# Prompt attention: causal trimming of the score and weight-times-value matmuls, and an exchange of the "ms" and "od" buffers in the decode attention

A Trainium2 kernel in Tile, reviewed for correctness before it was run.

## The reference

~~~python
import math, functools
import jax, jax.numpy as jnp
from jax import lax
import numpy as np
D_MODEL = 1024
BATCH = 1
SEQ = 1024
DEPTH = 2
DEC_BATCH = 8
DEC_SEQ = 4
PAST_LEN = 1024
PAGE_SIZE = 128
N_BRANCH = 4
BRANCH_W = D_MODEL // 2
POOL_WINDOWS = (2, 4, 8, 16)
POOL_GROUPS = len(POOL_WINDOWS)
POOL_GC = BRANCH_W // POOL_GROUPS
POOL_BUF = max(POOL_WINDOWS) - 1
SCONV_K = 3
CCONV_K = 31
HEAD_DK = 64
HEAD_DV = 2 * HEAD_DK
N_HEADS = BRANCH_W // HEAD_DV
ATTN_SCALE = HEAD_DK ** -0.5
ROPE_THETA = 10000.0
Q_BLOCK = 128
EPS = 1e-6
IN_SIZES = (BRANCH_W, 3 * BRANCH_W, 2 * BRANCH_W, N_HEADS * 2 * HEAD_DK, N_HEADS * 2 * HEAD_DK, N_HEADS * HEAD_DV, N_BRANCH * BRANCH_W, N_BRANCH * D_MODEL)
N_IN = sum(IN_SIZES)
kernel_name = 'hybrid_pool_conv_diffattn_step'
def _split(t, sizes):
    out, o = [], 0
    for s in sizes:
        out.append(t[..., o:o + s])
        o += s
    return out
def _rms(x, g):
    xf = x.astype(jnp.float32)
    y = xf * lax.rsqrt(jnp.mean(xf * xf, axis=-1, keepdims=True) + EPS)
    return (y * g.astype(jnp.float32)).astype(x.dtype)
def _layernorm(x, g, b):
    xf = x.astype(jnp.float32)
    mu = jnp.mean(xf, axis=-1, keepdims=True)
    xc = xf - mu
    y = xc * lax.rsqrt(jnp.mean(xc * xc, axis=-1, keepdims=True) + EPS)
    return (y * g.astype(jnp.float32) + b.astype(jnp.float32)).astype(x.dtype)
def _rope(t, pos):
    half = HEAD_DK // 2
    inv = jnp.power(ROPE_THETA, -jnp.arange(half, dtype=jnp.float32) / half)
    ang = pos.astype(jnp.float32)[:, None] * inv[None, :]
    cos = jnp.cos(ang)[None, :, None, None, :]
    sin = jnp.sin(ang)[None, :, None, None, :]
    tf = t.astype(jnp.float32)
    t1, t2 = tf[..., :half], tf[..., half:]
    return jnp.concatenate([t1 * cos - t2 * sin, t2 * cos + t1 * sin], axis=-1).astype(t.dtype)
def _causal_dwconv(u, prefix, w):
    k_w, ch = w.shape
    uu = jnp.concatenate([prefix.astype(u.dtype), u], axis=1)
    out = lax.conv_general_dilated(uu, w[:, None, :].astype(u.dtype), window_strides=(1,), padding='VALID',
                                   dimension_numbers=('NWC', 'WIO', 'NWC'), feature_group_count=ch)
    return out, uu[:, uu.shape[1] - (k_w - 1):]
def _pool_mixer(u, prefix, pos, w_pool, pool_scale):
    b, s, w_ch = u.shape
    uu = jnp.concatenate([prefix.astype(u.dtype), u], axis=1)
    cs = jnp.cumsum(uu.astype(jnp.float32), axis=1)
    cs = jnp.concatenate([jnp.zeros((b, 1, w_ch), jnp.float32), cs], axis=1)
    end = cs[:, POOL_BUF + 1:]
    means = []
    for g, win in enumerate(POOL_WINDOWS):
        sl = slice(g * POOL_GC, (g + 1) * POOL_GC)
        start = cs[:, POOL_BUF + 1 - win:POOL_BUF + 1 - win + s, sl]
        cnt = jnp.minimum(win, pos + 1).astype(jnp.float32)[None, :, None]
        means.append((end[..., sl] - start) / cnt)
    mean = jnp.stack(means, axis=2)
    d = (mean - u.reshape(b, s, POOL_GROUPS, POOL_GC).astype(jnp.float32)).astype(u.dtype)
    y = jnp.einsum('bsgc,gce->bsge', d, w_pool).reshape(b, s, w_ch) * pool_scale
    return y, uu[:, uu.shape[1] - POOL_BUF:]
def _diff_weights(s, lam):
    p = jax.nn.softmax(s, axis=-1)
    return p[:, :, 0] - lam * p[:, :, 1]
def _attend_prompt(q, k, v, lam):
    b, s = q.shape[:2]
    nb = s // Q_BLOCK
    qb = jnp.moveaxis(q.reshape(b, nb, Q_BLOCK, N_HEADS, 2, HEAD_DK), 1, 0)
    kpos = jnp.arange(s)
    def block(args):
        qi, bi = args
        sc = jnp.einsum('bqhjd,bkhjd->bhjqk', qi, k).astype(jnp.float32) * ATTN_SCALE
        qpos = bi * Q_BLOCK + jnp.arange(Q_BLOCK)
        sc = jnp.where(kpos[None, :] <= qpos[:, None], sc, -jnp.inf)
        wts = _diff_weights(sc, lam).astype(v.dtype)
        return jnp.einsum('bhqk,bkhe->bqhe', wts, v)
    o = lax.map(block, (qb, jnp.arange(nb)))
    return jnp.moveaxis(o, 0, 1).reshape(b, s, N_HEADS, HEAD_DV)
def _attend_sample(q, k, v, lam, k_past, v_past):
    t = q.shape[1]
    p_len = k_past.shape[1]
    s_past = jnp.einsum('bqhjd,bkhjd->bhjqk', q, k_past).astype(jnp.float32) * ATTN_SCALE
    s_new = jnp.einsum('bqhjd,bkhjd->bhjqk', q, k).astype(jnp.float32) * ATTN_SCALE
    causal = jnp.tril(jnp.ones((t, t), dtype=bool))
    sc = jnp.concatenate([s_past, jnp.where(causal, s_new, -jnp.inf)], axis=-1)
    wts = _diff_weights(sc, lam).astype(v.dtype)
    return (jnp.einsum('bhqk,bkhe->bqhe', wts[..., :p_len], v_past)
            + jnp.einsum('bhqk,bkhe->bqhe', wts[..., p_len:], v))
def _layer(x, c, pos, pool_pre, sconv_pre, cconv_pre, attend, lam_init,
           w_ada, b_ada, g_pre, g_post, w_in, w_pool, pool_scale, w_sconv, w_cconv,
           b_cconv, g_cnorm, b_cnorm, lambda_qk, g_subln, w_branch, w_o):
    b, s, _ = x.shape
    mod = jax.nn.silu(c) @ w_ada + b_ada
    shift, scale, gate = jnp.split(mod, 3, axis=-1)
    h = _rms(x, g_pre) * (1.0 + scale[:, None]) + shift[:, None]
    u_a, bch, glu, q, k, v, mgate, mrg = _split(h @ w_in, IN_SIZES)
    y_a, pool_new = _pool_mixer(u_a, pool_pre, pos, w_pool, pool_scale)
    b_g, c_g, h_b = _split(bch, (BRANCH_W, BRANCH_W, BRANCH_W))
    conv_b, sconv_new = _causal_dwconv(c_g * h_b, sconv_pre, w_sconv)
    y_b = b_g * conv_b
    val, gl = _split(glu, (BRANCH_W, BRANCH_W))
    conv_c, cconv_new = _causal_dwconv(val * jax.nn.sigmoid(gl), cconv_pre, w_cconv)
    y_c = jax.nn.silu(_layernorm(conv_c + b_cconv, g_cnorm, b_cnorm))
    q = _rope(q.reshape(b, s, N_HEADS, 2, HEAD_DK), pos)
    k = _rope(k.reshape(b, s, N_HEADS, 2, HEAD_DK), pos)
    v = v.reshape(b, s, N_HEADS, HEAD_DV)
    lq = lambda_qk.astype(jnp.float32)
    lam = jnp.exp(jnp.sum(lq[0] * lq[1])) - jnp.exp(jnp.sum(lq[2] * lq[3])) + lam_init
    o = _rms(attend(q, k, v, lam), g_subln) * (1.0 - lam_init)
    y_d = o.reshape(b, s, BRANCH_W)
    ys = jnp.stack([y_a, y_b, y_c, y_d], axis=2) * jax.nn.silu(mgate.reshape(b, s, N_BRANCH, BRANCH_W))
    br = jnp.einsum('bsnw,nwd->bsnd', ys, w_branch)
    merged = jnp.sum(jax.nn.sigmoid(mrg.reshape(b, s, N_BRANCH, D_MODEL)) * br, axis=2)
    out = _rms(merged @ w_o, g_post)
    return x + gate[:, None] * out, k, v, pool_new, sconv_new, cconv_new
def setup_inputs(seed: int = 0) -> dict:
    key = jax.random.key(seed)
    ks = iter(jax.random.split(key, 32))
    def nrm(shape, sc):
        return jax.random.normal(next(ks), shape, jnp.float32) * sc
    n_pages = PAST_LEN // PAGE_SIZE
    n_used = DEC_BATCH * n_pages
    n_pool = n_used + n_used // 4
    page_table = jax.random.permutation(next(ks), n_pool)[:n_used].reshape(DEC_BATCH, n_pages).astype(jnp.int32)
    return {
        'x_prompt': nrm((BATCH, SEQ, D_MODEL), 1.0),
        'x_sample': nrm((DEC_BATCH, DEC_SEQ, D_MODEL), 1.0),
        'cache_k': nrm((DEPTH, n_pool, PAGE_SIZE, N_HEADS, 2, HEAD_DK), 1.0),
        'cache_v': nrm((DEPTH, n_pool, PAGE_SIZE, N_HEADS, HEAD_DV), 1.0),
        'page_table': page_table,
        'state_pool': nrm((DEPTH, DEC_BATCH, POOL_BUF, BRANCH_W), 1.0),
        'state_sconv': nrm((DEPTH, DEC_BATCH, SCONV_K - 1, BRANCH_W), 1.0),
        'state_cconv': nrm((DEPTH, DEC_BATCH, CCONV_K - 1, BRANCH_W), 0.5),
        'c_prompt': nrm((BATCH, D_MODEL), 1.0),
        'c_sample': nrm((DEC_BATCH, D_MODEL), 1.0),
        'w_ada': nrm((DEPTH, D_MODEL, 3 * D_MODEL), 0.5 * D_MODEL ** -0.5),
        'b_ada': nrm((DEPTH, 3 * D_MODEL), 0.01),
        'g_pre': 1.0 + nrm((DEPTH, D_MODEL), 0.05),
        'g_post': 1.0 + nrm((DEPTH, D_MODEL), 0.05),
        'w_in': nrm((DEPTH, D_MODEL, N_IN), D_MODEL ** -0.5),
        'w_pool': nrm((DEPTH, POOL_GROUPS, POOL_GC, POOL_GC), POOL_GC ** -0.5),
        'pool_scale': 1.0 + nrm((DEPTH, BRANCH_W), 0.1),
        'w_sconv': nrm((DEPTH, SCONV_K, BRANCH_W), SCONV_K ** -0.5),
        'w_cconv': nrm((DEPTH, CCONV_K, BRANCH_W), CCONV_K ** -0.5),
        'b_cconv': nrm((DEPTH, BRANCH_W), 0.01),
        'g_cnorm': 1.0 + nrm((DEPTH, BRANCH_W), 0.05),
        'b_cnorm': nrm((DEPTH, BRANCH_W), 0.01),
        'lambda_qk': nrm((DEPTH, 4, HEAD_DK), 0.1),
        'g_subln': 1.0 + nrm((DEPTH, HEAD_DV), 0.05),
        'w_branch': nrm((DEPTH, N_BRANCH, BRANCH_W, D_MODEL), BRANCH_W ** -0.5),
        'w_o': nrm((DEPTH, D_MODEL, D_MODEL), D_MODEL ** -0.5),
    }
def reference(x_prompt, x_sample, cache_k, cache_v, page_table, state_pool, state_sconv, state_cconv,
              c_prompt, c_sample, w_ada, b_ada, g_pre, g_post, w_in, w_pool, pool_scale, w_sconv,
              w_cconv, b_cconv, g_cnorm, b_cnorm, lambda_qk, g_subln, w_branch, w_o):
    bp, sp = x_prompt.shape[:2]
    db, ds = x_sample.shape[:2]
    past = page_table.shape[1] * cache_k.shape[2]
    pos_p = jnp.arange(sp)
    pos_s = past + jnp.arange(ds)
    z_pool = jnp.zeros((bp, POOL_BUF, BRANCH_W), x_prompt.dtype)
    z_sconv = jnp.zeros((bp, SCONV_K - 1, BRANCH_W), x_prompt.dtype)
    z_cconv = jnp.zeros((bp, CCONV_K - 1, BRANCH_W), x_prompt.dtype)
    xp, xs = x_prompt, x_sample
    new_p = ([], [], [], [], [])
    new_s = ([], [], [], [], [])
    for l in range(DEPTH):
        lam_init = 0.8 - 0.6 * math.exp(-0.3 * l)
        wl = (w_ada[l], b_ada[l], g_pre[l], g_post[l], w_in[l], w_pool[l], pool_scale[l], w_sconv[l],
              w_cconv[l], b_cconv[l], g_cnorm[l], b_cnorm[l], lambda_qk[l], g_subln[l], w_branch[l], w_o[l])
        xp, kp, vp, pp, scp, ccp = _layer(xp, c_prompt, pos_p, z_pool, z_sconv, z_cconv,
                                          _attend_prompt, lam_init, *wl)
        k_past = cache_k[l, page_table].reshape(db, past, N_HEADS, 2, HEAD_DK)
        v_past = cache_v[l, page_table].reshape(db, past, N_HEADS, HEAD_DV)
        attend_s = functools.partial(_attend_sample, k_past=k_past, v_past=v_past)
        xs, ks_, vs_, ps, scs, ccs = _layer(xs, c_sample, pos_s, state_pool[l], state_sconv[l], state_cconv[l],
                                            attend_s, lam_init, *wl)
        for lst, t in zip(new_p, (kp, vp, pp, scp, ccp)):
            lst.append(t)
        for lst, t in zip(new_s, (ks_, vs_, ps, scs, ccs)):
            lst.append(t)
    k_prompt, v_prompt, pool_prompt, sconv_prompt, cconv_prompt = [jnp.stack(t) for t in new_p]
    k_sample, v_sample, pool_sample, sconv_sample, cconv_sample = [jnp.stack(t) for t in new_s]
    return (xp, xs, k_prompt, v_prompt, pool_prompt, sconv_prompt, cconv_prompt,
            k_sample, v_sample, pool_sample, sconv_sample, cconv_sample)
_drawn_inputs = setup_inputs
def setup_inputs(seed=0):
    import zlib
    import numpy as np
    out = dict(_drawn_inputs(seed))
    spreads = {}
    factors = {'g_post': 2.696,
     'b_cconv': 8.0,
     'g_cnorm': 6.752,
     'b_cnorm': 59.437,
     'lambda_qk': 7.467,
     'g_subln': 6.191,
     'pool_scale': 4.757}
    for name, (base, spread) in spreads.items():
        noise = np.random.default_rng([zlib.crc32(name.encode()), seed]).standard_normal(out[name].shape)
        drawn = base * np.exp(spread * noise) if base else spread * noise
        out[name] = __import__('jax').numpy.asarray(drawn.astype(out[name].dtype))
    for name, factor in factors.items():
        out[name] = (out[name] * factor).astype(out[name].dtype)
    return out
~~~

## The kernel before

This version passed the check below.

Parts that the change does not touch are left out, as marked.

~~~python
import math
from collections import deque
from contextlib import ExitStack
import concourse.bass as bass
import concourse.tile as tile
from concourse import mybir
from concourse._compat import with_exitstack
F32 = mybir.dt.float32
F32R = mybir.dt.float32r
BF16 = mybir.dt.bfloat16
I32 = mybir.dt.int32
AF = mybir.ActivationFunctionType
ALU = mybir.AluOpType
AX = mybir.AxisListType
P = 128
D = 1024
SEQ = 1024
DEPTH = 2
NB = 8
NT = 4
NS = NB * NT
T = SEQ + NS
TB = T // 3
NPR = SEQ - 2 * TB
KC = D // P
HD = 64
NH = 4
PAST = 1024
PAGE = 128
NPG = PAST // PAGE
NPOOL = NB * NPG + NB * NPG // 4
EPS = 1e-6
NEG = -1e30
NREG = 48
NWA = 8
HALVES = range(4), range(4, 8)
DI = (4, 2)
DY = ((14, 4), (6, 4))
GST = True
NOSYNC = mybir.DependencyInfo(mybir.DependencyClass.NoSync, mybir.DependencyReason.SCHED_ONLY)
O_A, O_B, O_C, O_HB = 0, 512, 1024, 1536
O_VAL, O_GL = 2048, 2560
O_Q, O_K, O_V = 3072, 3584, 4096
O_MG, O_MRG = 4608, 6656
BR_A, BR_B, BR_C, BR_D = 0, 1, 2, 3
MERGE_ORDER = (BR_A, BR_B, BR_D, BR_C)
# ... lines 47 to 63 left out
UNITS = layer_units()
NU = len(UNITS)
assert len(set(UNITS)) == NU == 108
VEC = {}
# ... lines 68 to 72 left out
NVEC = _o
CST = {}
# ... lines 75 to 78 left out
NCST = _o
@with_exitstack
def step_kernel(ctx, tc, xT, wst, wada, kc, vc, ptab, stp, sts, stc, cT, vecs, wpool, lamqk, cst, rope,
# ... lines 82 to 85 left out
    class Pool:
        def __init__(self, name, side=None, bufs=1, **kw):
            self.g = tc.tile_pool(name=name, bufs=bufs, side=side, **kw)
            self.p = self.g.__enter__()
        def __call__(self, tag, *dims, rows=P, bufs=None, dt=F32):
            return self.p.tile([rows, *dims], dt, tag=tag, name=f"{tag}_t", bufs=bufs)
        def close(self):
            self.g.__exit__(None, None, None)
    LEFT, RIGHT = "left", "right"
# ... lines 95 to 105 left out
    GG = const("GG", KC, 9)
# ... lines 107 to 110 left out
    pt = const.p.tile([1, NB * NPG], I32, tag="pt", name="pt_t")
# ... lines 112 to 120 left out
    def mm():
# ... lines 122 to 125 left out
        return psA("mm", 512)[:, 0:TB]
    def ms(n=512):
        return psA("ms", 512)[:, 0:n]
    def cv(name, l, i=0, n=1):
        o, _ = VEC[name]
# ... lines 131 to 135 left out
    class Ring:
# ... lines 137 to 141 left out
        def add(self, src):
            self.q.append(src)
            self.fin.append(False)
            return len(self.q) - 1
        def load(self, t):
            self.queue.dma_start(out=t, in_=self.q[self.nd])
            self.st[self.nd] = t
            self.nd += 1
        def pump(self, upto, eng=None, load=True):
            while True:
                while load and self.nd < min(len(self.q), self.ns + self.nst):
                    if isinstance(self.q[self.nd], tuple):
                        self.nd += 1
                    else:
                        self.load(self.pool("wst", 1024, bufs=self.nst))
                i = self.ns
                if i >= self.nd or i > upto:
                    return
                if i not in self.dest:
                    if len(self.own) >= self.nhl and not self.fin[self.own[-self.nhl]]:
                        return
                    self.own.append(i)
                hi, lo = self.dest.get(i) or [self.pool(n, 1024, bufs=self.nhl) for n in ("whi", "wlo")]
                if isinstance(self.q[i], tuple):
                    for t, src in zip((hi, lo), self.q[i]):
                        self.queue.dma_start(out=t, in_=src)
                else:
                    st = self.st.pop(i)
                    sc.activation(out=R(hi), in_=st, func=AF.Copy)
                    (eng or ve).tensor_tensor(out=R(lo), in0=st, in1=hi, op=ALU.subtract)
                self.hl[i] = (hi, lo)
                self.ns += 1
        def get(self, i):
# ... lines 175 to 180 left out
    NST, NHL = 2, 3
    rmain = Ring(wp, NST, NHL)
    last_mm = [None]
    def pace(inst, on=None):
        on = on or last_mm[0]
        if on is not None:
            tc.add_manual_dep(inst.ins, on.ins.name, NOSYNC, reason="pacing")
    def gemm(out, pairs, first=True, last=True, hook=None, on=None):
        n = len(pairs)
        for i, (lh, rh) in enumerate(pairs):
            last_mm[0] = m = te.matmul(out=out, lhsT=R(lh), rhs=R(rh), start=first and i == 0, stop=last and i == n - 1)
            if on and i == 0:
                pace(m, on)
            if hook and i % 8 == 7 and i < n - 1:
                hook()
    def three(wh, wl, xh, xl, ks, c0, n):
        c = slice(c0, c0 + n)
        return [(w[:, k], x[:, k, c]) for w, x in ((wh, xh), (wl, xh), (wh, xl)) for k in ks]
    side, fill, later, nxt = deque(), deque(), deque(), deque()
# ... lines 200 to 242 left out
    def ada_close(l, n, acc, m18):
        pb = ms().rearrange("p (a b) -> p a b", b=P)
        sc.activation(out=m18, in_=acc, func=AF.Copy)
        for j in range(4):
# ... lines 247 to 264 left out
    def npr(b):
        return TB if b < 2 else NPR
    def two(t):
        return [t[:, 0], t[:, 1]]
    def rstd_of(x, scale, parts, yt, pb=None):
        n = x.shape[-1]
        y, t = yt
        pb = ms(n) if pb is None else pb
        if parts:
            hi, lo = parts
            sc.activation(out=R(hi), in_=x, func=AF.Copy, scale=scale)
            ve.scalar_tensor_tensor(out=R(lo), in0=x, scalar=scale, in1=hi, op0=ALU.mult, op1=ALU.subtract)
            for i in range(2):
                te.matmul(out=pb, lhsT=R(ones), rhs=R(parts[i]), start=i == 0, stop=i == 1)
        else:
            te.matmul(out=pb, lhsT=ones, rhs=x, start=True, stop=True)
            ve.tensor_scalar(out=pb, in0=pb, scalar1=scale, scalar2=None, op0=ALU.mult)
# ... lines 282 to 286 left out
    def sumsq(x, t, acc):
        for i in range(2):
            k = slice(4 * i, 4 * i + 4)
            o = t[:, k] if t.shape[1] == KC else t
            sc.activation(out=o, in_=x[:, k], func=AF.Square)
            ve.tensor_reduce(out=acc[:, i], in_=o.rearrange("p k n -> p n k"), axis=AX.X, op=ALU.add)
# ... lines 293 to 341 left out
    def layer(l, pos, hh, hl, begun, psB):
# ... lines 343 to 345 left out
        def drive(units, sides=1, fills=(0,), order=None, begun={}):
            items = order or [(u, b) for u in range(len(units)) for b in range(3)]
            for n, (u, b) in enumerate(items):
                key, ev = units[u]
                i = pos[key]
                wh, wl = weights(i)
                pb, ks = (begun[u, b], HALVES[1]) if (u, b) in begun else (mm(), range(KC))
                gemm(pb, three(wh, wl, hh[b], hl[b], ks, 0, TB), first=(u, b) not in begun, hook=step_side if sides else None)
                ev(b, pb)
                after_item()
# ... lines 356 to 362 left out
        qp_ = Pool(f"qp{l}", LEFT, reuse_waits="tile")
        ep = Pool(f"ep{l}", RIGHT, reuse_waits="tile")
        knew, qsv = ep("knew", NH, NS), ep("qsv", NH, NS)
        vnew, gds = ep("vnew", NH, P, rows=NS), ep("gds", NH, NS)
        wn, fin, qf = ep("wn", P), ep("fin", 64), ep("qf", 64)
        for t, n in (("rop", 4 * TB), ("tbb", T), ("vcm", T)):
            qp_(t, n)
        cosT, sinT = qp_("cos", T), qp_("sin", T)
        qs, ks = [qp_(f"q{j}", SEQ) for j in range(2)], [qp_(f"k{j}", SEQ) for j in range(2)]
        kl = qp_("kl", SEQ)
        vh, vl = qp_("vh", 8, P), qp_("vl", 8, P)
        gdt = {}
        sp.dma_start(out=cosT, in_=rope[0])
        sp.dma_start(out=sinT, in_=rope[1])
        def ev_rope(h, is_k):
            st = {}
            def ev(b, pb):
                if b == 0:
                    t = qp_("rop", 4 * TB) if is_k or h else qp_("tbb", T)
                    st["t"] = t.rearrange("p (a b) -> p a b", b=TB)
                sw, rr = st["t"][:, 2 + b % (2 if is_k or h else 1)], st["t"][:, b % 2]
                c = slice(b * TB, (b + 1) * TB)
                for g in range(4):
                    sc.activation(out=sw[32 * (g ^ 1):32 * (g ^ 1) + 32], in_=pb[32 * g:32 * g + 32], func=AF.Copy)
# ... lines 387 to 389 left out
                n = npr(b)
                cp = slice(b * TB, b * TB + n)
                for j in range(2):
                    r, o = slice(64 * j, 64 * j + 64), slice(64 - 64 * j, 128 - 64 * j)
                    d = (ks if is_k else qs)[j][:, cp]
                    sc.activation(out=R(d[r]), in_=rr[r, :n], func=AF.Copy)
                    if is_k:
                        gp.tensor_copy(out=R(d[o]), in_=rr[r, :n])
                    ve.tensor_tensor(out=R(kl[r, cp] if is_k else d[o]), in0=rr[r, :n], in1=d[r], op=ALU.subtract)
                if is_k:
                    gp.dma_start(out=k_o[l, h, :, c], in_=rr)
                if b == 2:
                    sc.activation(out=(knew if is_k else qsv)[:, h], in_=rr[:, n:], func=AF.Copy)
                    kqdone[h] += 1
            return ev
        def ev_v(h):
            st = {}
            def tr(t0, t1):
                def f():
                    vcm = st["t"]
                    pb = ms().rearrange("p (a b) -> p a b", b=P)
                    n = t1 - t0
                    for t in range(t0, t1):
                        te.transpose(out=pb[:, t - t0], in_=vcm[:, t * P:(t + 1) * P], identity=ident)
                    if t1 == 8:
                        te.transpose(out=pb[:NS, 3], in_=vcm[:, SEQ:], identity=ident)
                    sc.activation(out=R(vh[:, t0:t1]), in_=pb[:, :n], func=AF.Copy)
                    ve.tensor_tensor(out=R(vl[:, t0:t1]), in0=pb[:, :n], in1=vh[:, t0:t1], op=ALU.subtract)
                    if t1 == 8:
                        sc.activation(out=vnew[:, h], in_=pb[:NS, 3], func=AF.Copy)
                        vdone[h] = True
                return f
            def ev(b, pb):
                if b == 0:
                    st["t"] = qp_("vcm", T)
                vcm = st["t"]
                c = slice(b * TB, (b + 1) * TB)
                sc.activation(out=vcm[:, c], in_=pb, func=AF.Copy)
                gp.dma_start(out=v_o[l, h, :, c], in_=vcm[:, c])
                nxt.append(tr((0, 2, 5)[b], (2, 5, 8)[b]))
            return ev
        def ev_gate_d(h):
            def ev(b, pb):
                if b == 0:
                    gdt[h] = gq("gd", T)
                gd = gdt[h]
                th = gq("bth", TB, bufs=2)
                sc.activation(out=th, in_=pb, func=AF.Tanh, scale=0.5)
                ve.scalar_tensor_tensor(out=gd[:, b * TB:(b + 1) * TB], in0=th, scalar=1.0, in1=pb, op0=ALU.add, op1=ALU.mult)
                if b == 2:
                    sc.activation(out=gds[:, h], in_=gd[:, SEQ:], func=AF.Copy)
                    gdone[h] = True
            return ev
        def attn(h):
            E = [[ep(f"e{2 * i + j}", 1024) for j in range(2)] for i in range(2)]
            wt = [ep(f"e{4 + i}", 4, 256) for i in range(4)]
            od = ep("od", 1056)
            qz = ep("ms", 1024)[:, 0:512].rearrange("p (i j q) -> p i j q", i=2, j=2)
            gp.memset(qz, 0.0)
            def wtp(lo, k):
                return wt[2 * lo + k // 4][:, k % 4]
            def a_part(qb):
                n = (qb + 1) * P
                q0 = qb * P
                s = sml[:, qb % 4]
                S = [psS(f"s{j}", 1024) for j in range(2)]
                q1 = slice(q0, q0 + P)
                chunks = [slice(c0, c0 + min(512, max(n - c0, 256))) for c0 in range(0, n, 512)]
                for j in range(2):
                    r = slice(64 * j, 64 * j + 64)
                    sc.activation(out=R(qz[r, qb % 2, j]), in_=qs[j][r, q1], func=AF.Copy)
                for j in range(2):
                    for c in chunks:
                        gemm(S[j][:, c], [(qs[j][:, q1], ks[j][:, c])], last=False)
                        if c is chunks[-1]:
                            gemm(S[j][:, q1], [(identr, maskr)], first=False, last=False)
                        gemm(S[j][:, c], [(qz[:, qb % 2, j], kl[:, c])], first=False)
                    if j == 0:
                        yield
                for j in range(2):
                    ve.tensor_reduce(out=s[:, j:j + 1], in_=S[j][:, :n], axis=AX.X, op=ALU.max)
                    ve.tensor_scalar(out=s[:, 2 + j:3 + j], in0=s[:, j:j + 1], scalar1=-0.125, scalar2=None, op0=ALU.mult)
                for j in range(2):
                    sc.activation(out=E[qb % 2][j][:, :n], in_=S[j][:, :n], func=AF.Exp, bias=s[:, 2 + j:3 + j], scale=0.125,
                                  accum_out=s[:, 4 + j:5 + j])
                ve.reciprocal(out=s[:, 6:8], in_=s[:, 4:6])
                ve.tensor_scalar(out=s[:, 7:8], in0=s[:, 7:8], scalar1=nlam[l], scalar2=None, op0=ALU.mult)
                e0, e1 = E[qb % 2][0][:, :n], E[qb % 2][1][:, :n]
                ve.tensor_scalar(out=e0, in0=e0, scalar1=s[:, 6:7], scalar2=None, op0=ALU.mult)
                ve.scalar_tensor_tensor(out=e0, in0=e1, scalar=s[:, 7:8], in1=e0, op0=ALU.mult, op1=ALU.add)
            def t_part(qb):
                e0 = E[qb % 2][0]
                if qb % 2 == 0:
                    for lo in range(2):
                        gp.memset(wtp(lo, qb + 1)[:, 0:P], 0.0)
                c = slice((qb % 2) * P, (qb % 2) * P + P)
                for k0 in range(0, qb + 1, 4):
                    n = min(4, qb + 1 - k0)
                    pb = ms().rearrange("p (a b) -> p a b", b=P)
                    for k in range(n):
                        te.transpose(out=pb[:, k], in_=e0[:, (k0 + k) * P:(k0 + k + 1) * P], identity=ident)
                    hi, lo = wt[k0 // 4][:, :n, c], wt[2 + k0 // 4][:, :n, c]
                    sc.activation(out=R(hi), in_=pb[:, :n], func=AF.Copy)
                    ve.tensor_tensor(out=R(lo), in0=pb[:, :n], in1=hi, op=ALU.subtract)
            def pv(s):
                pb = ms(256)
                pr = []
                for k in range(2 * s + 2):
                    pr += [(vh[:, k], wtp(0, k)), (vh[:, k], wtp(1, k)), (vl[:, k], wtp(0, k))]
                gemm(pb, pr)
                sc.activation(out=od[:, s * 256:s * 256 + 256], in_=pb, func=AF.Copy)
            for qb in range(10):
                if qb >= 4 and qb % 2 == 0:
                    pv(qb // 2 - 2)
                while qb >= 5 and kqdone[h] < 2 or qb >= 7 and not vdone[h]:
                    yield
                if qb >= 2:
                    t_part(qb - 2)
                    yield
                if qb < 8:
                    yield from a_part(qb)
                    yield
            yield
            pv(3)
            yield
            while not gdone[h]:
                yield
            o = od[:, :SEQ]
            for i in range(2):
                c = slice(i * 512, i * 512 + 512)
                dg, yt = [ep(f"e{i + x}", 1024).rearrange("p (i n) -> p i n", i=2) for x in (0, 2)]
                msq = ep(f"e{4 + i}", 1024)[:, 0:512]
                sc.activation(out=msq, in_=o[:, c], func=AF.Square)
                rs = rstd_of(msq, 1.0 / P, two(dg), two(yt))
                ve.tensor_tensor(out=o[:, c], in0=o[:, c], in1=rs, op=ALU.mult)
                ve.scalar_tensor_tensor(out=o[:, c], in0=o[:, c], scalar=hv[:, l, 12:13], in1=gdt[h][:, c], op0=ALU.mult, op1=ALU.mult)
            gp.dma_start(out=ysp[2 * l + 1, h, :, 0:SEQ], in_=o)
        def decode(p):
            ring = [ep(f"e{i}", 1024) for i in (0, 1, 2, 3, 4, 5, 7)]
            if p == 0 and GST:
                ring.append(gq("gd", T)[:, 0:1024])
            spare = ep("od", 1056)[:, 0:1024]
            pad = ep("e6", 1024)
            S = psS("s0", 1024)
            tiles = [(kc, [(b + 4 * y, 4 * hf + j) for j in range(4)]) for hf in range(2) for b in range(4) for y in range(2)]
            tiles += [(vc, [(4 * bh + j, pg) for j in range(4)]) for pg in range(NPG) for bh in range(2)]
            bufs = {}
            def load(buf):
                i = len(bufs)
                if i < 32:
                    bufs[i] = buf
                    cache, pages_ = tiles[i]
                    for j, (b, pg) in enumerate(pages_):
                        r = page(b * NPG + pg)
                        sp.dma_start(out=buf[:, j * 256:(j + 1) * 256],
                                     in_=cache[l][bass.ds(r, 1), p].rearrange("a p n -> p (a n)"))
            def again(i):
                if not (bufs[i] is spare and len(bufs) >= 16):
                    load(bufs[i])
            def strided(t, rows, o, dims):
                f = t[rows]
                return bass.AP(tensor=f.tensor, offset=f.offset + o, ap=[f.ap[0], *dims])
            for t in ring + [spare]:
                load(t)
            gp.memset(pad, 0.0)
            for x in range(2):
                for j in range(2):
                    r = slice(64 * j, 64 * j + 64)
                    src = qsv[r, 2 * p + x].rearrange("p (t b) -> p b t", b=NB)
                    sc.activation(out=strided(pad, r, 256 * x + 4 * j, [[32, 8], [1, 4]]), in_=src, func=AF.Copy)
            yield from skip(DI[p])
            for i0 in range(0, 8, 2):
                for i in (i0 + 1, i0):
                    hf, b = divmod(i, 4)
                    for y in (1, 0):
                        w = bufs[2 * i + y].rearrange("p (g x n) -> p x g n", g=4, x=2)
                        for x in range(2):
                            r, c = 64 * x + 32 * y, 256 * x + 32 * (b + 4 * y) - 8 * b
                            te.matmul(out=S[r:r + 32, hf * 512:hf * 512 + 512], lhsT=pad[:, c:c + 32], rhs=w[:, x],
                                      start=b == 1, stop=b == 2)
                for k in range(2 * i0, 2 * i0 + 4):
                    again(k)
                yield from skip(DY[p][0])
            while not all(vdone[:2 * p + 3]):
                yield
            pt_ = ep("od", 1056)
            dsm = ep("ms", 1024)
            wd = dsm[:, 0:512].rearrange("p (g n) -> p g n", g=8)
            tmpd, osb = dsm[:, 512:768], dsm[:, 768:1024]
            Sn = ms(32)
            for x in range(2):
                h = 2 * p + x
                gp.memset(qf, 0.0)
                for j in range(2):
                    r = slice(64 * j, 64 * j + 64)
                    ve.tensor_copy(out=qf[r].rearrange("p (b j t) -> p j b t", b=NB, j=2)[:, j],
                                   in_=qsv[r, h].rearrange("p (t b) -> p b t", b=NB))
                te.matmul(out=Sn[64 * x:64 * x + 64], lhsT=qf, rhs=knew[:, h], start=True, stop=False, skip_group_check=True)
            te.matmul(out=Sn, lhsT=ident, rhs=cc("maskdec"), start=False, stop=True, skip_group_check=True)
            yield
            s = decs
            ve.tensor_reduce(out=s[:, 0:1], in_=S, axis=AX.X, op=ALU.max)
            ve.tensor_reduce(out=s[:, 1:2], in_=Sn, axis=AX.X, op=ALU.max)
            ve.tensor_scalar(out=s[:, 1:2], in0=s[:, 0:1], scalar1=s[:, 1:2], scalar2=-0.125, op0=ALU.max, op1=ALU.mult)
            sc.activation(out=pt_[:, 0:1024], in_=S, func=AF.Exp, bias=s[:, 1:2], scale=0.125, accum_out=s[:, 2:3])
            sc.activation(out=pt_[:, 1024:], in_=Sn, func=AF.Exp, bias=s[:, 1:2], scale=0.125, accum_out=s[:, 3:4])
            ve.tensor_tensor(out=s[:, 4:5], in0=s[:, 2:3], in1=s[:, 3:4], op=ALU.add)
            ve.reciprocal(out=s[:, 4:5], in_=s[:, 4:5])
            ve.tensor_tensor(out=s[:, 4:5], in0=s[:, 4:5], in1=lamrow[l], op=ALU.mult)
            ve.tensor_scalar(out=pt_, in0=pt_, scalar1=s[:, 4:5], scalar2=None, op0=ALU.mult)
            gp.memset(pad, 0.0)
            gp.memset(wn, 0.0)
            yield
            yield
            for g0 in (0, 4):
                pb = ms()
                for i in range(4):
                    te.transpose(out=pb[:, i * P:(i + 1) * P], in_=pt_[:, (g0 + i) * P:(g0 + i + 1) * P], identity=ident)
                w = pb.rearrange("p (u j q) -> p j u q", j=2, q=NT)
                t = tmpd.rearrange("p (u q) -> p u q", q=NT)
                sc.activation(out=t, in_=w[:, 1], func=AF.Copy)
                ve.tensor_tensor(out=wd[:, g0:g0 + 4].rearrange("p g (u q) -> p (g u) q", q=NT), in0=w[:, 0], in1=t, op=ALU.add)
            pb = ms(P)[:NS]
            te.transpose(out=pb, in_=pt_[:, 1024:1056], identity=ident)
            w = pb.rearrange("p (x a g j q) -> p j x a g q", x=2, a=2, g=4, j=2)
            t = tmpd[:NS, 0:64].rearrange("p (x a g q) -> p x a g q", x=2, a=2, g=4)
            wv = wn[:NS].rearrange("p (g l a x q) -> p l x a g q", g=4, l=2, a=2, x=2)[:, 0]
            for x in range(2):
                sc.activation(out=t[:, x], in_=w[:, 1, x], func=AF.Copy)
                ve.tensor_tensor(out=wv[:, x], in0=w[:, 0, x], in1=t[:, x], op=ALU.add)
            def pads(pg):
                w = pad[:, 256 * (pg % 4):256 * (pg % 4) + 256]
                src = wd[:, pg].rearrange("p (x b q) -> p x b q", x=2, q=NT)
                sc.activation(out=strided(w, slice(0, P), 0, [[4, 2], [32, 8], [1, 4]]), in_=src, func=AF.Copy)
                return w
            load(ep("od", 1056)[:, 0:1024])
            nw = [pads(pg) for pg in range(3)]
            yield
            yield
            O = psS("s0", 1024)[:, 0:256]
            te.matmul(out=O, lhsT=wn[:NS], rhs=vnew[:, 2 * p:2 * p + 2].rearrange("p a b -> p (a b)"), start=True, stop=False)
            for pg in range(NPG):
                w = nw[pg]
                for bh in (1, 0):
                    v = bufs[16 + 2 * pg + bh]
                    for j in range(3, -1, -1):
                        c = 32 * (4 * bh + j) - 8 * bh
                        te.matmul(out=O[32 * j:32 * j + 32], lhsT=w[:, c:c + 32], rhs=v[:, j * 256:(j + 1) * 256],
                                  start=False, stop=bh == 0 and pg == NPG - 1)
                for bh in range(2):
                    load(bufs[16 + 2 * pg + bh])
                if pg + 3 < NPG:
                    nw.append(pads(pg + 3))
                yield from skip(DY[p][1])
            sc.activation(out=osb, in_=O, func=AF.Copy)
            yield
            pb = ms(64)
            for x in range(2):
                te.matmul(out=pb[:, 32 * x:32 * x + 32], lhsT=osb[:, x * P:(x + 1) * P], rhs=cc("sel")[:, 32 * x:32 * x + 32],
                          start=x == 0, stop=x == 1, skip_group_check=True)
            sc.activation(out=fin, in_=pb, func=AF.Copy)
            sqd, yd = wn[:, 0:64], wn[:, 64:128]
            sc.activation(out=sqd, in_=pb, func=AF.Square)
            yield
            ve.tensor_tensor(out=fin, in0=fin, in1=rstd_of(sqd, 1.0 / P, None, (yd, qf)), op=ALU.mult)
            ve.scalar_tensor_tensor(out=fin, in0=fin, scalar=hv[:, l, 12:13],
                                    in1=gds[:, 2 * p:2 * p + 2].rearrange("p a b -> p (a b)"), op0=ALU.mult, op1=ALU.mult)
            for x in range(2):
                gp.dma_start(out=ysp[2 * l + 1, 2 * p + x, :, SEQ:], in_=fin[:, 32 * x:32 * x + 32])
        bt = {}
        def ub_cols(b):
            return [(slice(2 + b * TB, 2 + b * TB + npr(b)), slice(0, npr(b)))] + \
                ([(slice(1042, 1074), slice(NPR, TB))] if b == 2 else [])
        def ev_bc(c):
            def ev(b, pb):
# ... lines 665 to 713 left out
        uc_, uh, ub = (lambda c: win(O_C, c, ev_bc(c))), (lambda c: win(O_HB, c, ev_bh(c))), (lambda c: win(O_B, c, ev_bb(c)))
        setup_lambda(l, ep("od", 1056)[:, 0:4 * HD].rearrange("p (a b) -> p a b", a=4))
        psm["M"] = None
        first = kvq(0)
        drive(first, order=[(u, b) for b in range(2) for u in range(3)], begun=begun)
        if psB:
            psB.close()
        psS = Pool(f"psS{l}", space=bass.MemoryType.PSUM)
        side.append(attn(0))
        drive(first, order=[(u, 2) for u in range(3)])
        rmain.queue = sc
        for i in range(NREG):
# ... lines 726 to 777 left out
        def conv(c, u):
# ... lines 779 to 790 left out
            def tap(k):
                def f():
                    a, v = st["a"][:, 0:SEQ], u[:, k:k + SEQ]
                    if k == 0:
                        ve.tensor_scalar(out=a, in0=v, scalar1=w(0), scalar2=cv("b_cconv", l, c), op0=ALU.mult, op1=ALU.add)
                    else:
                        pace(ve.scalar_tensor_tensor(out=a, in0=v, scalar=w(k), in1=a, op0=ALU.mult, op1=ALU.add))
                    if k == 30:
# ... lines 799 to 803 left out
        FR = (2,)
        gl = lambda c: [win(O_GL, c, ev_gl(c)), win(O_VAL, c, ev_val(c))]
        drive(gl(0) + gl(1) + gl(2), 1, FR)
        drain_side()
        ep.close()
        psS.close()
        yp = Pool(f"yp{l}", RIGHT, reuse_waits="tile")
# ... lines 811 to 840 left out
        def pool(c):
            cur, lo = u_a, 0
            for m in range(c + 1):
                st = 1 << m
                nx = s_a[(c - m) % 2]
                lo += st
                a0 = 1039 + 8 * lo
                gp.tensor_tensor(out=nx[:, lo:1039], in0=cur[:, lo:1039], in1=cur[:, lo - st:1039 - st], op=ALU.add)
                gp.tensor_tensor(out=nx[:, a0:1191], in0=cur[:, a0:1191], in1=cur[:, a0 - 8 * st:1191 - 8 * st], op=ALU.add)
                cur = nx
            o_, _ = CST["ptab"]
            gp.tensor_tensor(out=cur[:, 15:30], in0=cur[:, 15:30], in1=cs[:, o_ + 15 * c:o_ + 15 * c + 15], op=ALU.mult)
            for d, s_ in ((slice(0, SEQ), slice(15, 1039)), (slice(SEQ, T), slice(1159, 1191))):
                w = cur[:, s_]
                ve.scalar_tensor_tensor(out=w, in0=w, scalar=1.0 / (2 << c), in1=u_a[:, s_], op0=ALU.mult, op1=ALU.subtract)
# ... lines 856 to 859 left out
            for b in range(3):
                pb = ms(TB)
                cl = slice(b * TB, (b + 1) * TB)
                gemm(pb, [(wph[:, c], dh[:, cl]), (wph[:, c], dl[:, cl]), (wpl[:, c], dh[:, cl])])
                g = ga[c % 2][:, cl]
                ve.scalar_tensor_tensor(out=g, in0=pb, scalar=hv[:, l, c:c + 1], in1=g, op0=ALU.mult, op1=ALU.mult)
# ... lines 866 to 907 left out
        def layernorm():
            for b in range(3):
                cl = slice(b * TB, (b + 1) * TB)
                x, t = lnp("lx", 4, TB), lnp("lt", 4, TB)
                s1, s2 = lnp("ls1", TB), lnp("ls2", TB)
# ... lines 913 to 915 left out
                yield from skip(3)
                pb = ms(TB)
                te.matmul(out=pb, lhsT=ones, rhs=s1, start=True, stop=True)
                ve.scalar_tensor_tensor(out=x, in0=pb.unsqueeze(1).to_broadcast([P, 4, TB]), scalar=-1.0 / 512, in1=x,
# ... lines 920 to 933 left out
        def ev_gate_c(c):
            st = {}
            def ev(b, pb):
                if b == 0:
                    st["x"] = lnp("rld", T, bufs=2)
                    dq.dma_start(out=st["x"], in_=csp[l, c])
                cl = slice(b * TB, (b + 1) * TB)
                th = lnp("ls1", TB) if b % 2 else lnp("ls2", TB)
                x = st["x"][:, cl]
                sc.activation(out=th, in_=pb, func=AF.Tanh, scale=0.5)
# ... lines 944 to 957 left out
        for mi, n in enumerate(MERGE_ORDER):
# ... lines 959 to 964 left out
            for dp in range(4):
# ... lines 966 to 971 left out
                for x in range(2):
# ... lines 973 to 976 left out
                    for b in range(3):
                        cl = slice(b * TB, (b + 1) * TB)
                        pb = mm()
                        gemm(pb, three(wh[:, x], wl[:, x], yh, yl, range(4), b * TB, TB))
                        th = ths[x][:, cl]
                        if mi == 0:
                            ve.scalar_tensor_tensor(out=mg[:, d, cl], in0=th, scalar=1.0, in1=pb, op0=ALU.add, op1=ALU.mult)
                        else:
                            ve.scalar_tensor_tensor(out=th, in0=th, scalar=1.0, in1=pb, op0=ALU.add, op1=ALU.mult)
                            gp.tensor_tensor(out=mg[:, d, cl], in0=mg[:, d, cl], in1=th, op=ALU.add)
# ... lines 987 to 1005 left out
        wop = Pool(f"wop{l}", RIGHT, reuse_waits="tile")
        last = l + 1 == DEPTH
        nh = ([], [])
        make_G(l)
        if not last:
            make_A(l + 1)
        wo = [pos[("wo", d)] for d in range(KC)]
# ... lines 1013 to 1015 left out
        for b in range(3):
            n = npr(b)
            ob, xb = op("ob", KC, TB, bufs=2), op("xb", KC, TB)
            gp.dma_start(out=xb, in_=(xT if l == 0 else xmid)[b])
            ssq = op("ssq", TB)
            for d in range(KC):
                wh, wl = weights(wo[d])
                pb = mm()
                gemm(pb, three(wh, wl, mh[b], ml[b], range(KC), 0, TB))
                sc.activation(out=ob[:, d, :n], in_=pb[:, :n], func=AF.Copy, scale=GG[:, d, 0:1])
                if b == 2:
                    sc.activation(out=ob[:, d, n:], in_=pb[:, n:], func=AF.Copy)
                s_ = ssq if d == 0 else op("sq", TB, bufs=2)
                sc.activation(out=s_, in_=pb, func=AF.Square)
                if d:
                    (gp if d < KC - 1 else ve).tensor_tensor(out=ssq, in0=ssq, in1=s_, op=ALU.add)
                if b == 2:
                    rmain.done(wo[d])
# ... lines 1034 to 1036 left out
            for d in range(0, KC, 2):
                o_, x_ = ob[:, d:d + 2], xb[:, d:d + 2]
                ve.scalar_tensor_tensor(out=o_, in0=rs.unsqueeze(1).to_broadcast([P, 2, TB]), scalar=-0.5, in1=o_,
                                        op0=ALU.mult, op1=ALU.mult)
                (gp if d % 4 else ve).tensor_tensor(out=x_, in0=x_, in1=o_, op=ALU.add)
            if not last:
                gp.dma_start(out=xmid[b], in_=xb)
                rs = rstd_of(sumsq(xb, ob, op("acc", 2, TB)), 1.0 / D, two(op("parts", 2, TB)), two(op("yt", 2, TB)))
                for t, x in zip(nh, "hl"):
                    t.append(hpool(f"h{x}{b}", KC, TB))
                norm_apply(l + 1, b, xb, ob, rs, nh[0][b], nh[1][b])
            else:
                for d in range(0, KC, 4):
                    sp.dma_start(out=y_o[b][:, d:d + 4], in_=xb[:, d:d + 4])
# ... lines 1051 to 1055 left out
    with tc.manual_schedule(engines={mybir.EngineType.SP}):
# ... lines 1057 to 1072 left out
        def rstd_x(b):
            t, y = two(accs[b])
            pb = ms(TB)
            for i in range(2):
                tx = su("tx", 4, TB, bufs=2)
# ... lines 1078 to 1104 left out
        for i in range(NHL):
            rmain.load(su(f"w{i}", 1024))
        sp.dma_start(out=xb0[1], in_=xT[1])
        ada_first(2, psA("mm", 512))
        make_A(0, 0, 4)
        rmain.pump(NHL - 1, load=False)
        ada_load(1)
        ada_load(3)
# ... lines 1113 to 1115 left out
        def first_half(b):
            norm_apply(0, b, xb0[b], xb0[b], accs[b][:, 0], h[0][b], h[1][b], HALVES[0])
            for u in range(3):
                pb = begun[u, b] = sb.pop(0)
                wh, wl = [w.rearrange("p (k n) -> p k n", n=P) for w in rmain.get(u)]
                gemm(pb, three(wh, wl, h[0][b], h[1][b], HALVES[0], 0, TB), last=False)
        first_half(0)
        rstd_x(1)
        first_half(1)
        for n in (1, 3):
            ada_first(n, ms())
        make_A(0, 4, 4)
        rstd_x(2)
        su.close()
        for b in range(3):
            norm_apply(0, b, xb0[b], xb0[b], accs[b][:, 0], h[0][b], h[1][b], HALVES[1] if b < 2 else range(KC))
        sx.close()
        for l in range(DEPTH):
# ... lines 1134 to 1140 left out
_OUT_SHAPES = [
# ... lines 1142 to 1145 left out
def _consts():
# ... lines 1147 to 1162 left out
    put("sel", sel)
    pt = [[(2 << g) / min(2 << g, i + 1) for i in range(15)] for g in range(4)]
    put("ptab", np.tile(np.array(pt, np.float32).reshape(1, 60), (P, 1)))
    half = HD // 2
# ... lines 1167 to 1170 left out
    rope = np.stack([np.tile(cos, (4, 1)), np.concatenate([-sin, sin, -sin, sin], 0)])
    return c, np.ascontiguousarray(rope)
def _layout(x):
# ... lines 1174 to 1180 left out
    for i, u in enumerate(UNITS):
        if u[0] == "in":
            w[:, i] = x["w_in"][:, :, u[1]:u[1] + P].reshape(DEPTH, KC, P, P).transpose(0, 2, 1, 3)
        elif u[0] == "br":
            w[:, i] = x["w_branch"][:, u[1], :, u[2] * 256:u[2] * 256 + 256].reshape(DEPTH, 4, P, 2, P) \
                .transpose(0, 2, 3, 1, 4).reshape(DEPTH, P, KC, P)
        else:
            w[:, i] = x["w_o"][:, :, u[1] * P:u[1] * P + P].reshape(DEPTH, KC, P, P).transpose(0, 2, 1, 3)
    f["wst"] = w.reshape(DEPTH, NU, P, KC * P)
# ... lines 1190 to 1226 left out
_INS = ["xT", "wst", "wada", "kc", "vc", "ptab", "stp", "sts", "stc", "cT", "vecs", "wpool", "lamqk", "cst", "rope"]
def kernel(**inputs):
# ... lines 1229 to 1236 left out
    for name in _INS:
        a = _np.ascontiguousarray(laid[name])
        arrays[f"in_{name}_dram"] = a
        args.append(nc.dram_tensor(f"in_{name}_dram", a.shape, _mybir.dt.from_np(a.dtype), kind="ExternalInput").ap())
    for i, shape in enumerate(_OUT_SHAPES):
        args.append(nc.dram_tensor(f"out_{i}_dram", shape, F32, kind="ExternalOutput").ap())
# ... lines 1243 to 1247 left out
~~~

## The change

The change stops the prompt attention from computing on blocks that causality makes empty. Score chunks now end exactly at the diagonal. The product with V covers only the live 128 columns of the odd diagonal key block, so the zero-filling memsets are no longer needed. The key blocks are reordered so that the matmul that closes the accumulation spans all 256 columns. In decode, the softmax tile moves to the "ms" slot and the small scratch tile to "od".

~~~diff
--- before.py
+++ after.py
@@ -443,9 +443,9 @@
         def attn(h):
             E = [[ep(f"e{2 * i + j}", 1024) for j in range(2)] for i in range(2)]
             wt = [ep(f"e{4 + i}", 4, 256) for i in range(4)]
             od = ep("od", 1056)
-            qz = ep("ms", 1024)[:, 0:512].rearrange("p (i j q) -> p i j q", i=2, j=2)
+            qz = ep("ms", 1056)[:, 0:512].rearrange("p (i j q) -> p i j q", i=2, j=2)
             gp.memset(qz, 0.0)
             def wtp(lo, k):
                 return wt[2 * lo + k // 4][:, k % 4]
             def a_part(qb):
@@ -453,9 +453,9 @@
                 q0 = qb * P
                 s = sml[:, qb % 4]
                 S = [psS(f"s{j}", 1024) for j in range(2)]
                 q1 = slice(q0, q0 + P)
-                chunks = [slice(c0, c0 + min(512, max(n - c0, 256))) for c0 in range(0, n, 512)]
+                chunks = [slice(c0, min(c0 + 512, n)) for c0 in range(0, n, 512)]
                 for j in range(2):
                     r = slice(64 * j, 64 * j + 64)
                     sc.activation(out=R(qz[r, qb % 2, j]), in_=qs[j][r, q1], func=AF.Copy)
                 for j in range(2):
@@ -478,11 +478,8 @@
                 ve.tensor_scalar(out=e0, in0=e0, scalar1=s[:, 6:7], scalar2=None, op0=ALU.mult)
                 ve.scalar_tensor_tensor(out=e0, in0=e1, scalar=s[:, 7:8], in1=e0, op0=ALU.mult, op1=ALU.add)
             def t_part(qb):
                 e0 = E[qb % 2][0]
-                if qb % 2 == 0:
-                    for lo in range(2):
-                        gp.memset(wtp(lo, qb + 1)[:, 0:P], 0.0)
                 c = slice((qb % 2) * P, (qb % 2) * P + P)
                 for k0 in range(0, qb + 1, 4):
                     n = min(4, qb + 1 - k0)
                     pb = ms().rearrange("p (a b) -> p a b", b=P)
@@ -492,12 +489,12 @@
                     sc.activation(out=R(hi), in_=pb[:, :n], func=AF.Copy)
                     ve.tensor_tensor(out=R(lo), in0=pb[:, :n], in1=hi, op=ALU.subtract)
             def pv(s):
                 pb = ms(256)
-                pr = []
-                for k in range(2 * s + 2):
-                    pr += [(vh[:, k], wtp(0, k)), (vh[:, k], wtp(1, k)), (vl[:, k], wtp(0, k))]
-                gemm(pb, pr)
+                for k in (*range(2 * s), 2 * s + 1, 2 * s):
+                    c = slice(128 * (k % 2) if k == 2 * s + 1 else 0, 256)
+                    gemm(pb[:, c], [(v[:, k], wtp(lo, k)[:, c]) for v, lo in ((vh, 0), (vh, 1), (vl, 0))],
+                         first=k == 0, last=k == 2 * s)
                 sc.activation(out=od[:, s * 256:s * 256 + 256], in_=pb, func=AF.Copy)
             for qb in range(10):
                 if qb >= 4 and qb % 2 == 0:
                     pv(qb // 2 - 2)
@@ -571,10 +568,10 @@
                     again(k)
                 yield from skip(DY[p][0])
             while not all(vdone[:2 * p + 3]):
                 yield
-            pt_ = ep("od", 1056)
-            dsm = ep("ms", 1024)
+            pt_ = ep("ms", 1056)
+            dsm = ep("od", 1056)
             wd = dsm[:, 0:512].rearrange("p (g n) -> p g n", g=8)
             tmpd, osb = dsm[:, 512:768], dsm[:, 768:1024]
             Sn = ms(32)
             for x in range(2):
@@ -621,9 +618,9 @@
                 w = pad[:, 256 * (pg % 4):256 * (pg % 4) + 256]
                 src = wd[:, pg].rearrange("p (x b q) -> p x b q", x=2, q=NT)
                 sc.activation(out=strided(w, slice(0, P), 0, [[4, 2], [32, 8], [1, 4]]), in_=src, func=AF.Copy)
                 return w
-            load(ep("od", 1056)[:, 0:1024])
+            load(ep("ms", 1056)[:, 0:1024])
             nw = [pads(pg) for pg in range(3)]
             yield
             yield
             O = psS("s0", 1024)[:, 0:256]
~~~

## The check

The check is the build for the chip, then a run in the instruction-level simulator with its race detector on. The run must end, and the outputs must be finite and agree with the reference within bounds. The ways it can end:

A. it passes
B. a data race: two accesses to the same memory (SBUF, PSUM or DRAM) that nothing orders, a PSUM bank conflict among them
C. a semaphore race: a wait that different increments can meet, or an increment or clear that is not ordered with a wait and can change what the wait sees
D. deadlock or hang: instructions wait on each other for ever, whether the build finds the cycle, the simulator stops, or the run times out
E. NaN or inf turns up in an output or on the way
F. wrong values: finite, but they differ from the reference by more than the check allows
G. a read of memory that was never written or still holds another tile's data, or an access out of bounds
H. the build refuses the kernel: no space, an operand or instruction that the hardware rules do not allow, or a check of the builder such as low-precision accumulation
I. the chip stops the program with an error

## The review, before the run

**PSUM accumulation in `pv` (highest risk).** The loop is `for k in (*range(2 * s), 2 * s + 1, 2 * s)` with `first=k == 0, last=k == 2 * s`. `gemm` turns this into `start=first and i == 0`.

- s=1: the order is 0, 1, 3, 2. Block 0 starts all 256 columns, block 3 adds into 128:256, and block 2 closes all 256. This is right.
- s=2 and s=3 also begin with k=0. These are right.
- s=0: `range(0)` is empty, so the order is 1, 0. Block 1 runs first with `first=False`, giving three matmuls into `pb[:, 128:256]` with neither start nor stop. Block 0 then runs with `start=True` over `pb[:, 0:256]`.

The Trainium skill's PSUM page says a starting matmul clears the written bits of the bank and overwrites its output. Whatever block 1 left in columns 128:256 is therefore discarded. `od[:, 128:256]` gets only keys 0..127.

Queries 128..255 lose keys 128..255: query 128 loses its own key, and query 255 loses half of its 256 keys. This happens in every head of both layers. `o` is then normalised, gated and stored to `ysp`, so it reaches `y_o` and, through layer 1, that layer's K and V. An eighth of the prompt rows lose much of one branch, far beyond rounding error.

Nothing nonfinite need survive, because the overwrite also removes any stale data that block 1 accumulated onto.

**Could something stop earlier?** Block 1's matmuls are the first to touch a fresh "ms" PSUM tile, and they accumulate. Where an earlier tile's matmul left the bits set, the add consumes old bytes, and a strict ownership check could refuse it. The `skip_group_check=True` elsewhere (the `Sn` and `sel` matmuls) shows that a group check exists. `pv` does not pass that flag, so the check could object to an accumulation with no open group. Neither is certain from the code shown.

**Weight tiles after the memset removal.** `t_part(qb)` writes blocks 0..qb in half `qb % 2`. `pv(s)` reads both halves of blocks 0..2s, written by `t_part(2s)` and `t_part(2s+1)`. It reads only 128:256 of block 2s+1, written by `t_part(2s+1)`. The unwritten half is never read. Safe.

**Score chunks.** For n=128 the chunk is 0:128, and for n=640 the chunks are 0:512 and 512:640. Each chunk stays in one bank, and `q1` lies inside the last chunk. Each chunk has its own start, and its final `kl` matmul covers the whole chunk. The softmax reads `S[j][:, :n]`, all of it written. Matmuls of N=128 on these operand types already existed in the mask product. Safe.

**Decode buffers.**
- `pt_` uses 1056 columns of "ms", which is now declared 1056 at all three sites. `dsm` uses 1024 of the 1056 columns in "od".
- `dsm` follows `spare` in "od". The K matmuls on `spare` precede its first write, and `again` does not reload `spare` once 16 loads have been made.
- `load(ep("ms", 1056)[:, 0:1024])` follows every transpose that reads `pt_`, as the old "od" load did. No new slot cycle appears.
- `osb` and `wd` stay in "od" until their last use. The next `attn` or `decode` takes "od" and "ms" in code order.

**Space.** "ms" grows by 32 floats, or 128 bytes per partition. The remaining margin is not visible, but the growth is small.

**Ordering.** No manual semaphore is added, and tile tracking orders the copy out of `pb` after the matmuls.

The place that deserves the least trust is `first=k == 0` in `pv` at s=0. The start flag should follow the first block in issue order, and s=0 should run block 0 first and close on a matmul that covers the region.

A 4%, B 3%, C 0%, D 2%, E 5%, F 45%, G 22%, H 18%, I 1%.

Forecast: F.

## The result

The version read memory that it had not written, or went out of bounds.

~~~text
RuntimeError: Attempt to read data for psum tensor ms_t_1327 (id: 35) accessed memory that's potentially conflicting with
  - ms_t_816 (line 91, id: 30)
~~~

## The repair

A later version passed the same check. Against the failing version:

~~~diff
--- before.py
+++ after.py
@@ -484,22 +484,23 @@
                     n = min(4, qb + 1 - k0)
                     pb = ms().rearrange("p (a b) -> p a b", b=P)
                     for k in range(n):
                         te.transpose(out=pb[:, k], in_=e0[:, (k0 + k) * P:(k0 + k + 1) * P], identity=ident)
                     hi, lo = wt[k0 // 4][:, :n, c], wt[2 + k0 // 4][:, :n, c]
                     sc.activation(out=R(hi), in_=pb[:, :n], func=AF.Copy)
                     ve.tensor_tensor(out=R(lo), in0=pb[:, :n], in1=hi, op=ALU.subtract)
             def pv(s):
                 pb = ms(256)
-                for k in (*range(2 * s), 2 * s + 1, 2 * s):
-                    c = slice(128 * (k % 2) if k == 2 * s + 1 else 0, 256)
-                    gemm(pb[:, c], [(v[:, k], wtp(lo, k)[:, c]) for v, lo in ((vh, 0), (vh, 1), (vl, 0))],
-                         first=k == 0, last=k == 2 * s)
+                pr = [(v, lo, k) for k in range(2 * s + 2) for v, lo in ((vh, 0), (vh, 1), (vl, 0))]
+                pr = pr[:-4] + pr[-3:] + pr[-4:-3]
+                for i, (v, lo, k) in enumerate(pr):
+                    c = slice(P if k == 2 * s + 1 else 0, 256)
+                    gemm(pb[:, c], [(v[:, k], wtp(lo, k)[:, c])], first=i == 0, last=i == len(pr) - 1)
                 sc.activation(out=od[:, s * 256:s * 256 + 256], in_=pb, func=AF.Copy)
             for qb in range(10):
                 if qb >= 4 and qb % 2 == 0:
                     pv(qb // 2 - 2)
                 while qb >= 5 and kqdone[h] < 2 or qb >= 7 and not vdone[h]:
                     yield
                 if qb >= 2:
                     t_part(qb - 2)
                     yield
~~~

## Why

**The fault.** It lies in how the new loop in `pv` places the start flag:

`for k in (*range(2 * s), 2 * s + 1, 2 * s):` with `first=k == 0, last=k == 2 * s`.

`gemm` passes `start=first and i == 0` to each matmul, so `start` is true only on the first matmul of block 0.

- For s = 1, 2 and 3 the key order is 0, 1, 3, 2; then 0 to 3, 5, 4; then 0 to 5, 7, 6. Block 0 leads, its slice is `0:256`, and the whole output of `pb` is started before anything accumulates.
- For s = 0, `range(0)` is empty and the order is 1, 0. Block 1 comes first with `first=False`. Its slice starts at 128·(1 % 2) = 128, so three matmuls accumulate into `pb[:, 128:256]`.

**The message.** `pb = ms(256)` is a fresh tile of the PSUM tag "ms", in a slot that earlier "ms" tiles have used. An accumulating matmul reads its output where the written bits are set. At s = 0 that read comes before any write of this tile, while the bytes still belong to an earlier tile. This is "Attempt to read data for psum tensor ms_t_1327", with `ms_t_816` as the earlier tile. The run stops there, before any output is compared.

The text says psum, so the tile is not the SBUF tile that `ep` also tags "ms". The exchange of "ms" and "od" in `decode` is therefore not what was reported.

**The repair.** It touches only `pv`. The products are listed per matmul, block 0 first. `pr = pr[:-4] + pr[-3:] + pr[-4:-3]` moves one product, (`vl`, 0) of block 2s, to the end.

At s = 0 the order becomes two products of block 0 over `0:256`, three of block 1 over `128:256`, then the last of block 0 over `0:256`. With `first=i == 0` the start flag follows issue order and lands on a 256-wide output. All 256 columns are begun before the half-width products add to them, and the closing matmul is again 256 wide.

This cures the fault. Besides removing the read of foreign bytes, it stops the late start from discarding block 1's sum, and the later version passed with its values compared.

The misplaced flag is the cause. `first=i == 0` on the old order would start `128:256`, and block 0 would then reach `0:128`, which this tile had not written, without a start. By the page that the review cites, the start clears the written bits of the whole bank, so the chip would overwrite `0:128`; the `sel` matmuls in `decode` rely on the same behaviour, with `skip_group_check=True`. Whether the checks would take that form in `pv` was not run. Writing `P` for 128 has no bearing, nor has issuing each product through its own `gemm` call in itself; that lets a single product be moved.

The score chunks, the removed memsets and the decode exchange are unchanged in the repair, so the passing run clears them.

**Not settled.** The message names no instruction, head or layer. That the reader is in `pv` follows from the repair; that it is the s = 0 call follows from the arithmetic above. Which earlier use `ms_t_816` was is not shown.

## On a chip

Yes, the chip would give wrong numbers with no error. By the Trainium skill's PSUM page, a matmul that begins a group clears the written bits of its bank and overwrites its output, so block 0's late start would discard block 1's sum in columns 128:256, and prompt queries 128 to 255 would lose keys 128 to 255. This rests on that page and on the order in the code; no chip run is shown.

## The review in hindsight

The review found the faulty line, the s = 0 order and the missing start flag, but chose F and gave G only 22%. The step that went wrong is under "Could something stop earlier?": it says "the add consumes old bytes, and a strict ownership check could refuse it", and then "Neither is certain from the code shown."

It left open whether reading a recycled tile's bytes would be refused and let the end result decide the letter. The simulator does refuse an accumulating matmul's read of bytes that still belong to an earlier tile. The code showed the rest: `pb = ms(256)` is a new tile of a tag used throughout the kernel, its first matmul has `start` false, and nothing has written `pb` before it. That read comes ahead of the lost sum and far ahead of the comparison of outputs, so G was the first failure to expect.

The account of the lost sum still holds for a chip. Finding the removed memsets, the score chunks and the decode exchange safe was right: the later version keeps all three and passed.

## What to carry to other kernels

When the order of an accumulation changes, write out the issue order for every trip, the smallest above all, and check that the first matmul issued carries the start flag and covers every column that later ones add to. A flag tied to an index value such as `k == 0` can stop following the order once the list is permuted. An accumulating matmul reads its output where the written bits are set, so on a recycled PSUM tile a group that opens without a start can read another tile's bytes, and here the simulator refused that before any values were compared. On a chip the same mistake can give wrong sums with no error, as the Trainium skill's PSUM page states for misplaced start flags.
